# A change to a kernel

A Trainium2 kernel in raw Bass. Each change is traced through the code before it is run; then its result is given, and at the end why.

## The inputs

From the reference program:

~~~python
D_MODEL = 1024
BATCH = 1
SEQ = 256
DEPTH = 2
CHUNK = 64
MEM_LEN = 256
POOL_GROUPS = 4
POOL_WINDOWS = (2, 4, 8, 16)
POOL_WIDTH = D_MODEL // 2
POOL_GC = POOL_WIDTH // POOL_GROUPS
N_HEADS = 8
HEAD_DIM = 64
ATTN_WIDTH = N_HEADS * HEAD_DIM
IDX_HEADS = 8
IDX_DIM = 64
TOPK_MAX = 256
Q_BLOCK = 128
ATTN_SCALE = HEAD_DIM ** -0.5
IDX_W_SCALE = (IDX_DIM ** -0.5) * (IDX_HEADS ** -0.5)
MEM_HEADS = 4
MEM_HEAD_DIM = 128
MEM_WIDTH = MEM_HEADS * MEM_HEAD_DIM
MEM_SCALE = MEM_HEAD_DIM ** -0.5
N_BRANCH = 3
REL_BUCKETS = 32
REL_MAX_DIST = 1024
EPS = 1e-6
NEG = -1e30
IN_SPLITS = (POOL_WIDTH, POOL_WIDTH,
             ATTN_WIDTH, ATTN_WIDTH, ATTN_WIDTH, ATTN_WIDTH,
             IDX_HEADS * IDX_DIM, IDX_DIM, IDX_HEADS,
             MEM_WIDTH, MEM_WIDTH,
             N_BRANCH * D_MODEL)
IN_COLS = sum(IN_SPLITS)
DEPTH_2 = 1
N_META = 16
META_PAD = (-N_META) % CHUNK
DN_HEADS = 8
DN_DK = 128
DN_DV = 128
DN_QK = DN_HEADS * DN_DK
DN_VW = DN_HEADS * DN_DV
def setup_inputs(seed=0):
    out = dict(first_inputs(seed))
    for name, value in second_inputs(seed + 1).items():
        if name != "x":
            out[name + "_2"] = value
    return out
def setup_inputs(seed=0):
    import zlib
    import numpy as np
    out = dict(_drawn_inputs(seed))
    spreads = {}
    factors = {'pool_scale': 4.281,
     'mem_norm_g': 8.0,
     'norm1_w_2': 2.824,
     'dn_norm_w_2': 37.203,
     'norm2_w_2': 13.901,
     'final_norm_w_2': 8.267}
    for name, (base, spread) in spreads.items():
        noise = np.random.default_rng([zlib.crc32(name.encode()), seed]).standard_normal(out[name].shape)
        drawn = base * np.exp(spread * noise) if base else spread * noise
        out[name] = __import__('jax').numpy.asarray(drawn.astype(out[name].dtype))
    for name, factor in factors.items():
        out[name] = (out[name] * factor).astype(out[name].dtype)
    return out
~~~

## The kernel

This version passes the check below. Parts that the changes do not touch are left out, as marked.

~~~python
import math
from contextlib import ExitStack
import numpy as np
import concourse.bass as bass
from concourse import mybir
from concourse.alu_op_type import AluOpType as ALU
ACT = mybir.ActivationFunctionType
AX = mybir.AxisListType.X
F32 = mybir.dt.float32
F32R = mybir.dt.float32r
BF16 = mybir.dt.bfloat16
P = 128
D = 1024
KT = D // P
S = 256
NM = 16
T = NM + S
LAYERS = 2
HEADS, HD = 8, 64
TOPK = 64
MHEADS = 4
POOLG = 4
POOL_WINDOWS = (2, 4, 8, 16)
PAD = 8
ATTN_SCALE = HD ** -0.5
IDX_W_SCALE = (HD ** -0.5) * (HEADS ** -0.5)
MEM_SCALE = P ** -0.5
EPS = 1e-6
NEG = -1e30
TAKEN = -3e38
SLOTS = 4
BLK = KT * P
AHEAD = 2
MEM_GROUPS = 4
LAYER_GROUPS = 20
ACT_EVACS = 60
DVE_EVACS = 20
G_NORM, G_MEM, G_POOL, G_FINAL = 0, 16, 32, 40
G_NORM1, G_NORM2, G_FINAL2, G_DN = 48, 56, 64, 72
G_CONV, G_SC = 73, 73 + 24 * 5
G_COLS = G_SC + 8 * 3
DN = 8
C = 64
STEPS = 5
TP = STEPS * C
PADS = TP - T
FT = 22
C2_COLS = 6 * P + 13 * C
LEVELS = 6
G2 = MEM_GROUPS + LAYERS * LAYER_GROUPS
G_U, G_BR, G_WO, G_GU, G_DOWN = G2 + 6, G2 + 18, G2 + 22, G2 + 24, G2 + 35
E2 = 4 * MEM_GROUPS + LAYERS * ACT_EVACS
D2 = LAYERS * DVE_EVACS
FILL = {"start": (0, 1), "kv": (2,), "state": (3,), 0: (4,), 2: (5,), 3: (6,), 4: (7,), 5: (8,), 6: (9,), 7: (10,), 8: (11,),
        9: (12,), 10: (13,), 11: (14,), "new": (15,)}
DN_SCALE = P ** -0.5
UNITS = 8
PRE = 2
GATE_STEPS = STEPS - 1
def build(nc, a, out):
    with ExitStack() as ctx:
        def sb(name, shape, dt=F32, scope=ctx):
            return scope.enter_context(nc.sbuf_tensor(name, shape, dt))
        def sem(name):
            return ctx.enter_context(nc.semaphore(name))
        stream_ps = [ctx.enter_context(nc.psum_tensor(f"stream_ps{s}", [P, 512], F32)) for s in range(SLOTS)]
        free_ps = [ctx.enter_context(nc.psum_tensor(f"free_ps{i}", [P, 512], F32)) for i in range(4)]
        xT = sb("xT", [P, KT, T])
        h_hi = sb("h_hi", [P, KT, T], F32R)
        h_lo = sb("h_lo", [P, KT, T], F32R)
        wide = sb("wide", [P, KT, T])
# ... lines 72 to 76 left out
        ident, ones = cst[:, 0:P], cst[:, P:2 * P]
# ... lines 78 to 80 left out
        eps_col = sb("eps_col", [P, 1])
# ... lines 82 to 84 left out
            bias = sb("bias", [P, HEADS, S], scope=one)
# ... lines 86 to 126 left out
        with ExitStack() as two:
# ... lines 128 to 133 left out
            with ExitStack() as dn:
                qkvT = sb("qkvT", [P, 3, DN, TP], scope=dn)
                decay = sb("decay", [P, STEPS * DN, C], scope=dn)
                with ExitStack() as conv:
                    st_raw = sb("st_raw", [P, SLOTS, T + 4], scope=conv)
                    k_sq = sb("k_sq", [P, DN, T], scope=conv)
                    beta_strict = sb("beta_strict", [P, STEPS * DN, C], scope=conv)
                    wba = sb("wba", [P, KT, 4 * DN], scope=conv)
                    adt = sb("adt", [P, 2 * DN], scope=conv)
                    beta_t, dt_u, sp, log_decay = (sb(n, [P, STEPS, DN], scope=conv) for n in ("beta_t", "dt_u", "sp", "log_decay"))
                    exg = sb("exg", [P, 5, STEPS, DN], scope=conv)
                    gcol = sb("gcol", [P, STEPS * DN], scope=conv)
                    ea = sb("ea", [P, DN], scope=conv)
                lvl = sb("lvl", [P, 4, DN, C], scope=dn)
                n1 = [sb(f"n1_{m}", [P, 2, 4, C], scope=dn) for m in range(1, LEVELS - 1)]
# ... lines 149 to 162 left out
        h32p = oT
# ... lines 164 to 169 left out
        tri, tri_swap, after, rows_f, rows_b, same = (mat(i) for i in range(6))
# ... lines 171 to 174 left out
        hi_ready, lo_ready, blk_done, act_evac, dve_evac = (
            sem(n) for n in ("hi_ready", "lo_ready", "blk_done", "act_evac", "dve_evac"))
        sq_ready, ss_ready, rstd_ready, n32_ready, nhi_ready, nlo_ready = (
            sem(n) for n in ("sq_ready", "ss_ready", "rstd_ready", "n32_ready", "nhi_ready", "nlo_ready"))
# ... lines 179 to 184 left out
            sem(n) for n in ("qk_staged", "v_staged", "logit_done", "max_ready", "exp_ready", "prob_ready",
                             "softT_done", "softT_ready", "pv_done", "pv_used"))
        pads_ready, pooled_ready, mixed_done, mixed_used, y_ready = (
            sem(n) for n in ("pads_ready", "pooled_ready", "mixed_done", "mixed_used", "y_ready"))
        part_used, mhi_ready, mlo_ready = (sem(n) for n in ("part_used", "mhi_ready", "mlo_ready"))
        stored = sem("stored")
        c2_in, wba_in, ba_done, th_ready, u_ready, ewu_ready, g_ready, gsum_done, gsum_ready, scal_ready = (
            sem(n) for n in ("c2_in", "wba_in", "ba_done", "th_ready", "u_ready", "ewu_ready", "g_ready", "gsum_done",
                             "gsum_ready", "scal_ready"))
        gd_ready, e_done, e_used, e_ready, expe_ready, decay_ready = (
            sem(n) for n in ("gd_ready", "e_done", "e_used", "e_ready", "expe_ready", "decay_ready"))
        zeros_ready, conv_done, silu_ready, l2sq_ready, l2_done, l2_used, l2rs_ready, l2_ready, x_out, x_back = (
            sem(n) for n in ("zeros_ready", "conv_done", "silu_ready", "l2sq_ready", "l2_done", "l2_used", "l2rs_ready", "l2_ready", "x_out", "x_back"))
        dn_staged, dnv_staged, kkq_done, kkq_used, l_ready, lvl_ready, at_ready, vk_done, vk_used, vT_used, vdec_ready, ks_done, r_ready = (
# ... lines 199 to 207 left out
        held = sem("held")
# ... lines 209 to 213 left out
        def split_hi(act, G, s):
            act.wait_ge(w_in[s], 16 * (G + 1))
            act.wait_ge(blk_done, 4 * G + s + 1)
            nc.scalar.activation(w_hi[s][:, :, :], raw[:, s, :].rearrange("p (k n) -> p k n", k=KT),
                                 ACT.Copy).then_inc(hi_ready, 1)
        def split_lo(dve, G, s):
            dve.wait_ge(hi_ready, 4 * G + s + 1)
            nc.vector.tensor_tensor(w_lo[s][:, :, :], raw[:, s, :].rearrange("p (k n) -> p k n", k=KT),
                                    w_hi[s][:, :, :].bitcast(F32), ALU.subtract).then_inc(lo_ready, 1)
        def ahead(split, eng, G, s):
            split(eng, G + (s + AHEAD) // SLOTS, (s + AHEAD) % SLOTS)
        def mm3(ps, l_hi, l_lo, r_hi, r_lo, first, last):
            nc.tensor.matmul(ps, l_hi, r_hi, start=first, stop=False)
            nc.tensor.matmul(ps, l_hi, r_lo, start=False, stop=False)
            return nc.tensor.matmul(ps, l_lo, r_hi, start=False, stop=last)
        def block_cols(pe, G, s, free, free_at, r_hi, r_lo, parts=None):
            pe.wait_ge(lo_ready, 4 * G + s + 1 + SLOTS)
            pe.wait_ge(free, free_at)
            n = r_hi.shape[-1]
            for k in range(KT):
                if parts and k % 4 == 0:
                    pe.wait_ge(parts[0], parts[1] + k // 4)
                mm = mm3(stream_ps[s][:, 0:n], w_hi[s][:, k, :], w_lo[s][:, k, :], r_hi[:, k, :], r_lo[:, k, :],
                         k == 0, k == KT - 1)
            mm.then_inc(blk_done, 1)
        def block_rows(pe, G, s, free, free_at, l_hi, l_lo):
            pe.wait_ge(lo_ready, 4 * G + s + 2 + SLOTS)
            pe.wait_ge(free, free_at + 1)
            for t in range(2):
                for k in range(KT):
                    tok = slice(t * P, (t + 1) * P)
                    mm = mm3(stream_ps[s][:, t * S:(t + 1) * S].rearrange("p (j n) -> p j n", j=2), l_hi[:, k, tok], l_lo[:, k, tok],
                             w_hi_all[:, s:s + 2, k, :], w_lo_all[:, s:s + 2, k, :], k == 0, k == KT - 1)
            mm.then_inc(blk_done, 2)
        def evac(act, G, s, dst, func=ACT.Copy, scale=1.0):
            act.wait_ge(blk_done, 4 * G + s + 1 + SLOTS)
            n = dst.shape[-1] if len(dst.shape) == 2 else dst.shape[-1] * dst.shape[-2]
            src = stream_ps[s][:, 0:n]
            if len(dst.shape) == 3:
                src = src.rearrange("p (t n) -> p t n", n=dst.shape[-1])
            nc.scalar.activation(dst, src, func, scale=scale).then_inc(act_evac, 1)
        def evac_rows(act, G, s, dst):
            act.wait_ge(blk_done, 4 * G + s + 1 + SLOTS)
            src = stream_ps[s - s % 2][:, :].rearrange("p (t j n) -> p t j n", t=2, j=2)[:, :, s % 2, :]
            nc.scalar.activation(dst, src, ACT.Copy).then_inc(act_evac, 1)
# ... lines 259 to 261 left out
        def rstd_of(act, i, n):
            act.wait_ge(ss_ready, i + 1)
            nc.scalar.activation(rstd[:, 0:n], free_ps[0][:, 0:n], ACT.Ln, bias=eps_col[:, 0:1], scale=1.0 / D)
            nc.scalar.drain()
            nc.scalar.activation(rstd[:, 0:n], rstd[:, 0:n], ACT.Exp, scale=-0.5).then_inc(rstd_ready, 1)
        def sum_squares(pe, sq, i, sq_at):
            n = sq.shape[-1]
            for k in range(KT):
                pe.wait_ge(sq_ready, sq_at + k + 1)
                mm = nc.tensor.matmul(free_ps[0][:, 0:n], ones, sq[:, k, :], start=k == 0, stop=k == KT - 1)
            mm.then_inc(ss_ready, 1)
        def scale_rows(dve, dst, src, gain, half, ready):
            n = src.shape[-1]
            for k in range(4 * half, 4 * half + 4):
                op = nc.vector.scalar_tensor_tensor(out=dst[:, k, :], in0=src[:, k, :], scalar=gain(k),
                                                    in1=rstd[:, 0:n], op0=ALU.mult, op1=ALU.mult)
            op.then_inc(ready, 1)
        def gain_col(base, l=0):
            return lambda k: gains[:, bass.ds(base + KT * l + k, 1)]
        consts_ready = sem("consts_ready")
        @block.sync
        def _(sp):
            with sp.Fori(0, a["groups"]) as G:
                for s in range(SLOTS):
                    sp.wait_ge(lo_ready, 4 * G + s + 1)
                    sp.dma_start(raw[:, s, :], a["stream"][4 * G + s]).then_inc(w_in[s], 16)
            for s in range(AHEAD):
                sp.wait_ge(lo_ready, 4 * a["groups"] + s + 1)
                sp.dma_start(raw[:, s, :], a["stream"][4 * a["groups"] + s]).then_inc(w_in[s], 16)
            sp.wait_ge(stored, 32)
        @block.gpsimd
        def _(pool):
# ... lines 294 to 346 left out
            for zeros in (st_raw[:, :, 0:2], st_raw[:, :, T + 2:], h32p[:, :, 0:PADS], qkvT[:, :, :, 0:PADS], cx[:, :, 0:1], cx[:, :, T + 1:]):
                op = nc.gpsimd.memset(zeros, 0.0)
            op.then_inc(zeros_ready, 1)
            nc.gpsimd.memset(state[:, :, :, :], 0.0)
            pool.wait_ge(c2_in, 16)
            for d in range(2):
                nc.gpsimd.tensor_copy(at[:, d, :, :], eye_c.unsqueeze(1).broadcast_to([P, DN, C]))
            pool.wait_ge(g_ready, 1)
            by_step = lambda x: x.unsqueeze(1).broadcast_to([P, STEPS * DN, C])
            by_col = lambda x: x[:, :, :].rearrange("p t h -> p (t h)").unsqueeze(2).broadcast_to([P, STEPS * DN, C])
            nc.gpsimd.tensor_tensor(decay[:, :, :], by_step(tri_c), by_col(log_decay), ALU.mult).then_inc(gd_ready, 1)
            nc.gpsimd.tensor_tensor(beta_strict[:, :, :], by_step(strict), by_col(beta_t), ALU.mult)
            nc.gpsimd.drain()
            nc.gpsimd.tensor_tensor(beta_strict[:, :, :], beta_strict[:, :, :], by_step(upper), ALU.add)
            nc.gpsimd.drain()
            pool.wait_ge(e_used, STEPS)
            nc.gpsimd.tensor_tensor(decay[:, :, :], decay[:, :, :], by_step(sigma), ALU.mult).then_inc(e_ready, 1)
            for i, dst in enumerate((wide, k_sq)):
                pool.wait_ge(silu_ready, i + 1)
                for half in range(2):
                    hs = slice(4 * half, 4 * half + 4)
                    src = qkvT[:, i, hs, PADS:]
                    nc.gpsimd.tensor_tensor(dst[:, hs, :], src, src, ALU.mult).then_inc(l2sq_ready, 1)
                if i == 0:
                    pool.wait_ge(expe_ready, 1)
                    nc.gpsimd.tensor_tensor(decay[:, :, :], decay[:, :, :], beta_strict[:, :, :], ALU.mult).then_inc(decay_ready, 1)
            pool.wait_ge(l2_ready, 2)
            for buffer in n1:
                nc.gpsimd.memset(buffer[:, :, :, :], 0.0)
            with pool.Fori(0, STEPS) as t:
                nc.gpsimd.drain()
                pool.wait_ge(r_ready, 2 * t + 1)
                f, b = bass.ds(C * t, C), bass.ds(C * (STEPS - 1) - C * t, C)
                for slot, src, chunk in ((0, 1, f), (1, 1, b), (2, 0, b), (3, 1, b), (4, 1, f), (5, 0, f)):
# ... lines 381 to 410 left out
        def _(act):
# ... lines 412 to 444 left out
            with act.Fori(0, LAYERS) as l:
                G = G0 + LAYER_GROUPS * l
# ... lines 447 to 537 left out
            act.wait_ge(mlo_ready, 2 * LAYERS)
            act.dma_start(cst2[:, :], a["cst2"]).then_inc(c2_in, 16)
            act.dma_start(wba[:, :, :], a["wba"]).then_inc(wba_in, 16)
            act.dma_start(adt[:, :], a["adt"]).then_inc(wba_in, 16)
            for k in range(KT):
                if k % 4 == 0:
                    act.wait_ge(n32_ready, 2 * LAYERS + k // 4 + 1)
                nc.scalar.activation(wide[:, k, :], xT[:, k, :], ACT.Square).then_inc(sq_ready, 1)
            rstd_of(act, 2 + LAYERS, T)
            act.dma_start(a["x_spill"], xT[:, :, :]).then_inc(x_out, 16)
            def split_norm_hi(at):
                for half in range(2):
                    act.wait_ge(n32_ready, at + half + 1)
                    ks = slice(4 * half, 4 * half + 4)
                    nc.scalar.activation(h_hi[:, ks, :], h32t[:, ks, :], ACT.Copy).then_inc(nhi_ready, 1)
            split_norm_hi(2 * LAYERS + 2)
            act.wait_ge(wba_in, 32)
            nc.scalar.activation(ea[:, :], adt[:, 0:DN], ACT.Exp)
            act.wait_ge(ba_done, 1)
            ba = free_ps[1][:, 0:STEPS * 2 * DN].rearrange("p (t n) -> p t n", t=STEPS)
            nc.scalar.activation(beta_t[:, :, :], ba[:, :, 0:DN], ACT.Tanh, scale=0.5).then_inc(th_ready, 1)
            act.wait_ge(u_ready, 1)
            nc.scalar.activation(sp[:, :, :], sp[:, :, :], ACT.Exp)
            nc.scalar.drain()
            nc.scalar.activation(sp[:, :, :], sp[:, :, :], ACT.Ln, bias=ones[:, 0:1]).then_inc(ewu_ready, 1)
            def qkv_channels(i):
                for n in range(KT):
                    ahead(split_hi, act, G2 + 2 * i + n // SLOTS, n % SLOTS)
                    s = n % SLOTS
                    act.wait_ge(blk_done, SLOTS + 4 * G2 + 8 * i + n + 1)
                    if n >= SLOTS:
                        act.wait_ge(conv_done, 8 * i + n - SLOTS + 1)
                    nc.scalar.activation(st_raw[:, s, 2:T + 2], stream_ps[s][:, 0:T], ACT.Copy)
                    nc.scalar.activation(qkvT[:, bass.ds(i, 1), n, PADS:].rearrange("p a n -> p (a n)"), stream_ps[s][:, 0:T], ACT.Copy,
                                         scale=gains[:, bass.ds(G_CONV + 40 * i + 5 * n + 2, 1)]).then_inc(act_evac, 1)
                act.wait_ge(conv_done, 8 * i + 8)
                act.sem_inc(held, 1)
                qkv = qkvT[:, bass.ds(i, 1), :, PADS:].rearrange("p a h n -> p (a h) n")
                nc.scalar.activation(qkv, qkv, ACT.Silu).then_inc(silu_ready, 1)
            qkv_channels(0)
            act.wait_ge(gsum_done, 1)
            nc.scalar.activation(gcol[:, :], free_ps[2][:, 0:STEPS * DN], ACT.Copy)
            nc.scalar.activation(exg[:, :, :, :], free_ps[2][:, 0:5 * STEPS * DN].rearrange("p (i t h) -> p i t h", i=5, t=STEPS),
                                 ACT.Exp).then_inc(gsum_ready, 1)
            with act.Fori(1, 2) as i:
                qkv_channels(i)
            act.wait_ge(e_ready, 1)
            nc.scalar.activation(decay[:, :, :], decay[:, :, :], ACT.Exp).then_inc(expe_ready, 1)
            with act.Fori(2, 3) as i:
                qkv_channels(i)
            def unit(j, s, G, evacs):
                ahead(split_hi, act, G, s)
                if s in (0, 3):
                    dst = (cx[:, bass.ds(j, 1), 1:T + 1] if s == 0 else sz[:, bass.ds(j, 1), :]).rearrange("p a n -> p (a n)")
                    act.wait_ge(blk_done, SLOTS + 4 * G + s + 1)
                    act.sem_inc(held, 1)
                    nc.scalar.activation(dst, stream_ps[s % 2][:, 0:T], ACT.Copy if s == 0 else ACT.Silu).then_inc(act_evac, 1)
            def gate(n, s, G, evacs):
                ahead(split_hi, act, G, s)
                act.wait_ge(gate_stored, 16 * (n + 1))
                act.wait_ge(blk_done, SLOTS + 4 * G + s + 1)
                act.sem_inc(held, 1)
                nc.scalar.activation(gate_out[:, :], stream_ps[s % 2][:, 0:T], ACT.Tanh, scale=0.5).then_inc(act_evac, 1)
                act.wait_ge(act_evac, SLOTS + evacs + 3 + s)
                act.sem_inc(held, 1)
                act.dma_start(a["gate_spill"][:, bass.ds(n, 1), :].rearrange("p a n -> p (a n)"), gate_out[:, :]).then_inc(gate_stored, 16)
            act.wait_ge(zeros_ready, 1)
            act.wait_ge(x_out, 16)
            for n in range(4):
                act.wait_ge(l2_done, n + 1)
                for h in range(4):
                    op = nc.scalar.activation((wide, k_sq)[n // 2][:, 4 * (n % 2) + h, :], free_ps[h][:, 0:T], ACT.Ln, bias=eps_col[:, 0:1])
                op.then_inc(l2_used, 1)
                if n < 3:
                    unit(0, n, G_U, E2 + 24)
            nc.scalar.drain()
            for sq in (wide, k_sq):
                nc.scalar.activation(sq[:, :, :], sq[:, :, :], ACT.Exp, scale=-0.5).then_inc(l2rs_ready, 1)
            for m in range(3, 4 * PRE):
                unit(m // 4, m % 4, G_U + m // 4, E2 + 24 + 2 * (m // 4))
            act.sem_inc(vk_used, 1)
            act.sem_inc(gate_stored, 16)
            def step(t, gates):
                def fill(block):
                    j, evacs = PRE + t, E2 + 24 + 2 * PRE + 6 * t
                    G = G_U + PRE + 2 * t
                    if block < SLOTS:
                        unit(j, block, G, evacs)
                    elif gates:
                        gate(4 * t + block - SLOTS, block - SLOTS, G + 1, evacs)
                    else:
                        unit(j + 1, block - SLOTS, G + 1, evacs + 2)
                act.wait_ge(su_done, 2 * t + 2)
                act.sem_inc(held, 1)
                nc.scalar.activation(vs[:, :, 0, :], qkvT[:, 2, :, bass.ds(C * t, C)], ACT.Copy)
                nc.scalar.activation(vs[:, :, 1, :], qkvT[:, 2, :, bass.ds(C * (STEPS - 1) - C * t, C)], ACT.Copy).then_inc(dnv_staged, 1)
                for half in range(2):
                    act.wait_ge(vk_done, 2 * t + half + 1)
                    act.wait_ge(su_done, 2 * t + half + 1)
                    nc.scalar.activation(kT_rows[:, 4 * half:4 * half + 4, :], bank[half][2][:, :].rearrange("p (h n) -> p h n", h=4),
                                         ACT.Copy).then_inc(vk_used, 1)
                fill(0)
                fill(1)
                for level in range(1, LEVELS):
                    m = 1 << level
                    for half in range(2):
                        act.wait_ge(n1_done, 12 * t + 2 * level + half + 1)
                        src = bank[half][2][:, 0:2 * C]
                        if level < LEVELS - 1:
                            for d, rows in ((0, slice(0, C)), (1, slice(C, P))):
                                dst = n1[level - 1][rows, half, :, :].rearrange("p h (b i m) -> p (h b) i m", i=2, m=m)[:, :, 1 - d, :]
                                op = nc.scalar.activation(dst, src[rows, :].rearrange("p (n m) -> p n m", m=m), ACT.Copy)
                        else:
                            op = nc.scalar.activation(n1_last[:, half, :, :], src.rearrange("p (h c) -> p h c", h=4), ACT.Copy)
                        op.then_inc(n1_ready, 1)
                    fill(1 + level)
                for half in range(2):
                    hs = slice(4 * half, 4 * half + 4)
                    act.wait_ge(vnew_done, 2 * t + half + 2)
                    for d, rows in ((0, slice(0, C)), (1, slice(C, P))):
                        op = nc.scalar.activation(vo[rows, d, hs, :], bank[half][0][rows, :].rearrange("p (h n) -> p h n", h=4), ACT.Copy)
                    op.then_inc(vnew_ready, 1)
                fill(7)
# ... lines 661 to 697 left out
            def squares(G, D_at):
                with act.Fori(0, 2) as w:
                    for s in range(SLOTS):
                        ahead(split_hi, act, G + w, s)
                        act.wait_ge(dve_evac, SLOTS + D_at + 4 * w + s + 1)
                        act.wait_ge(mlo_ready, 2 * LAYERS + 2)
                        nc.scalar.activation(wide[:, bass.ds(4 * w + s, 1), :], xT[:, bass.ds(4 * w + s, 1), :],
                                             ACT.Square).then_inc(sq_ready, 1)
# ... lines 706 to 731 left out
        def _(dve):
# ... lines 733 to 760 left out
            with dve.Fori(0, LAYERS) as l:
                G = G0 + LAYER_GROUPS * l
# ... lines 763 to 803 left out
                def normalise(i, parts):
                    dve.wait_ge(exp_ready, i)
                    nc.vector.reciprocal(stat[:, 2, :], stat[:, 1, :])
                    nc.vector.drain()
                    for j, cols, c in parts:
                        op = nc.vector.tensor_scalar(soft[:, j, cols], soft[:, j, cols], stat[:, 2, c:c + 1], None, ALU.mult)
                    op.then_inc(prob_ready, 1)
                def split_y(src, dst_hi, dst_lo):
                    nc.vector.drain()
                    nc.vector.tensor_copy(dst_hi, src)
                    nc.vector.drain()
                    return nc.vector.tensor_tensor(dst_lo, src, dst_hi.bitcast(F32), ALU.subtract)
# ... lines 816 to 883 left out
                with dve.Fori(0, 2) as w:
                    for s in range(SLOTS):
                        ahead(split_lo, dve, G + 18 + w, s)
                        dve.wait_ge(blk_done, SLOTS + 4 * (G + 18 + w) + s + 1)
                        xt = xS[:, bass.ds(4 * w + s, 1), :].rearrange("p a n -> p (a n)")
                        nc.vector.tensor_tensor(xt, stream_ps[s][:, 0:S], xt, ALU.add).then_inc(dve_evac, 1)
            dve.wait_ge(rstd_ready, 2 + LAYERS)
            for half in range(2):
                scale_rows(dve, xS, xS, gain_col(G_FINAL), half, n32_ready)
            def split_norm(i, gain, at):
                dve.wait_ge(rstd_ready, i + 1)
                for half in range(2):
                    scale_rows(dve, h32t, xT, gain_col(gain), half, n32_ready)
                for half in range(2):
                    dve.wait_ge(nhi_ready, at + half + 1)
                    ks = slice(4 * half, 4 * half + 4)
                    nc.vector.tensor_tensor(h_lo[:, ks, :], h32t[:, ks, :], h_hi[:, ks, :].bitcast(F32),
                                            ALU.subtract).then_inc(nlo_ready, 1)
            split_norm(2 + LAYERS, G_NORM1, 2 * LAYERS)
            dve.wait_ge(th_ready, 1)
            dve.wait_ge(wba_in, 32)
            ba = free_ps[1][:, 0:STEPS * 2 * DN].rearrange("p (t n) -> p t n", t=STEPS)
            nc.vector.tensor_tensor(dt_u[:, :, :], ba[:, :, DN:], adt[:, DN:].unsqueeze(1).broadcast_to([P, STEPS, DN]), ALU.add)
            nc.vector.drain()
            nc.vector.scalar_tensor_tensor(out=sp[:, :, :], in0=dt_u[:, :, :], scalar=-1.0, in1=dt_u[:, :, :], op0=ALU.mult,
                                           op1=ALU.min).then_inc(u_ready, 1)
            nc.vector.tensor_scalar(beta_t[:, :, :], beta_t[:, :, :], 1.0, 0.5, ALU.add, ALU.mult)
            nc.vector.drain()
            dve.wait_ge(ewu_ready, 1)
            nc.vector.scalar_tensor_tensor(out=sp[:, :, :], in0=dt_u[:, :, :], scalar=0.0, in1=sp[:, :, :], op0=ALU.max, op1=ALU.add)
            nc.vector.drain()
            nc.vector.scalar_tensor_tensor(out=log_decay[:, :, :], in0=sp[:, :, :], scalar=-1.0,
                                           in1=ea[:, :].unsqueeze(1).broadcast_to([P, STEPS, DN]),
                                           op0=ALU.mult, op1=ALU.mult).then_inc(g_ready, 1)
            def qkv_taps(i):
                for n in range(0, KT, 2):
                    for m in (n, n + 1):
                        ahead(split_lo, dve, G2 + 2 * i + m // SLOTS, m % SLOTS)
                    dve.wait_ge(act_evac, SLOTS + E2 + 8 * i + n + 2)
                    for tap in (0, 1, 3, 4):
                        for m in (n, n + 1):
                            acc = qkvT[:, bass.ds(i, 1), m, PADS:].rearrange("p a n -> p (a n)")
                            op = nc.vector.scalar_tensor_tensor(out=acc, in0=st_raw[:, m % SLOTS, tap:tap + T],
                                                                scalar=gains[:, bass.ds(G_CONV + 40 * i + 5 * m + tap, 1)],
                                                                in1=acc, op0=ALU.mult, op1=ALU.add)
                            if tap == 4:
                                op.then_inc(conv_done, 1)
                        if tap < 4:
                            nc.vector.drain()
            dve.wait_ge(zeros_ready, 1)
            qkv_taps(0)
            dve.wait_ge(gsum_ready, 1)
            factor = lambda i, rows=slice(0, P): scal[rows, :, i * DN:(i + 1) * DN]
            f_rows, b_rows = slice(0, C), slice(C, P)
# ... lines 938 to 943 left out
            for i in range(3):
                op = nc.vector.tensor_copy(factor(3 + i), exg[:, 2 + i, :, :])
            op.then_inc(scal_ready, 1)
            for t in range(STEPS):
                steps = slice(t * DN, (t + 1) * DN)
                dve.wait_ge(e_done, t + 1)
                nc.vector.tensor_tensor(decay[:, steps, :], e_bank[t][:, :].rearrange("p (h c) -> p h c", h=DN),
                                        gcol[:, steps].unsqueeze(2).broadcast_to([P, DN, C]), ALU.subtract).then_inc(e_used, 1)
            with dve.Fori(1, 3) as i:
                qkv_taps(i)
            def unit(j, s, G, evacs):
                ahead(split_lo, dve, G, s)
                x = lambda at: cx[:, bass.ds(j, 1), at:at + T].rearrange("p a n -> p (a n)")
                acc = bcv[:, :]
                if s == 1:
                    dve.wait_ge(act_evac, SLOTS + evacs + 1)
                    dve.wait_ge(blk_done, SLOTS + 4 * G + s + 1)
                    nc.vector.tensor_tensor(x(1), stream_ps[s % 2][:, 0:T], x(1), ALU.mult).then_inc(dve_evac, 1)
                if s == 2:
                    nc.vector.drain()
                    nc.vector.tensor_scalar(acc, x(0), gains[:, bass.ds(G_SC + 3 * j, 1)], None, ALU.mult)
                    for tap in (1, 2):
                        nc.vector.drain()
                        nc.vector.scalar_tensor_tensor(out=acc, in0=x(tap), scalar=gains[:, bass.ds(G_SC + 3 * j + tap, 1)], in1=acc,
                                                       op0=ALU.mult, op1=ALU.add)
                    nc.vector.drain()
                    dve.wait_ge(blk_done, SLOTS + 4 * G + s + 1)
                    nc.vector.tensor_tensor(x(1), stream_ps[s % 2][:, 0:T], acc, ALU.mult).then_inc(dve_evac, 1)
            for n in range(4):
                unit(0, n, G_U, E2 + 24)
# ... lines 974 to 986 left out
                def fill(block):
                    j, G, evacs = PRE + t, G_U + PRE + 2 * t, E2 + 24 + 2 * PRE + 6 * t
                    if block < SLOTS:
                        unit(j, block, G, evacs)
                    elif gates:
                        ahead(split_lo, dve, G + 1, block - SLOTS)
                    else:
                        unit(j + 1, block - SLOTS, G + 1, evacs + 2)
# ... lines 995 to 1009 left out
                def right_side(half):
                    hs = slice(4 * half, 4 * half + 4)
                    dve.wait_ge(ks_done, 2 * t + half + 1)
                    for d in range(2):
                        c = (1 + d) * DN + 4 * half
                        nc.vector.tensor_tensor(vo[:, d, hs, :], bank[half][1 - d][:, :].rearrange("p (h n) -> p h n", h=4),
                                                sc[:, c:c + 4].unsqueeze(2).broadcast_to([P, 4, P]), ALU.mult)
                    nc.vector.drain()
                    for d, rows in dirs:
                        op = nc.vector.tensor_tensor(vb[rows, hs, :], vb[rows, hs, :], vo[rows, d, hs, :], ALU.add)
                    op.then_inc(r_ready, 1)
# ... lines 1021 to 1135 left out
        def _(pe):
# ... lines 1137 to 1157 left out
            with pe.Fori(0, LAYERS) as l:
                G = G0 + LAYER_GROUPS * l
                E = 4 * MEM_GROUPS + ACT_EVACS * l
# ... lines 1161 to 1177 left out
                def index_products(h):
                    rows, q = slice(HD * (h % 2), HD * (h % 2) + HD), iqT[:, h // 2, :]
                    nc.tensor.matmul(free_ps[h % 4][:, 0:P], q[rows, 0:P], ikT[rows, 0:P], start=True, stop=True)
                    nc.tensor.matmul(free_ps[h % 4][:, P:3 * P], q[rows, P:S], ikT[rows, :], start=True, stop=True).then_inc(idx_done, 1)
# ... lines 1182 to 1255 left out
                with pe.Fori(0, 3) as br:
                    pe.wait_ge(act_evac, SLOTS + E + ACT_EVACS)
                    pe.wait_ge(mixed_used, l + 2)
                    pe.wait_ge(y_ready, 6 * l + 6)
                    for s in range(SLOTS):
                        pe.wait_ge(lo_ready, 4 * (G + 15 + br) + s + 1 + SLOTS)
                        pe.wait_ge(dve_evac, DVE_EVACS * l + 4 * br + s + 1)
                        for c in range(2):
                            for k in range(4):
# ... lines 1265 to 1272 left out
                        block_cols(pe, G + 18 + w, s, dve_evac, DVE_EVACS * l + 12 + 4 * w + s + 1, hS_hi, hS_lo)
            sum_squares(pe, wideS, 1 + LAYERS, 8 + 8 * LAYERS)
            sum_squares(pe, wide, 2 + LAYERS, 16 + 8 * LAYERS)
            pe.wait_ge(n32_ready, 2 * LAYERS + 4)
            pe.wait_ge(zeros_ready, 1)
            pe.wait_ge(wba_in, 32)
            for t in range(STEPS):
                for d, chunk in ((0, t), (1, STEPS - 1 - t)):
                    for k in range(KT):
                        mm = nc.tensor.matmul(free_ps[1][d * C:(d + 1) * C, t * 2 * DN:(t + 1) * 2 * DN], h32p[:, k, chunk * C:(chunk + 1) * C],
                                              wba[:, k, d * 2 * DN:(d + 1) * 2 * DN], start=k == 0, stop=k == KT - 1)
            mm.then_inc(ba_done, 1)
            pe.wait_ge(dve_evac, SLOTS + D2)
            def qkv(G):
                for s in range(SLOTS):
                    block_cols(pe, G, s, act_evac, E2 + 4 * (G - G2) + s + 1, h_hi, h_lo, (nlo_ready, 2 * LAYERS + 1) if G is G2 and s == 0 else None)
            for w in range(2):
                qkv(G2 + w)
            pe.wait_ge(g_ready, 1)
            pe.wait_ge(c2_in, 16)
            for i, m in enumerate((tri, tri_swap, after, rows_f, rows_b)):
                mm = nc.tensor.matmul(free_ps[2][:, i * STEPS * DN:(i + 1) * STEPS * DN], m,
                                      log_decay[:, :, :].rearrange("p t h -> p (t h)"), start=True, stop=True)
            mm.then_inc(gsum_done, 1)
            pe.wait_ge(gd_ready, 1)
            for t in range(STEPS):
                if t == 3:
                    pe.wait_ge(gsum_ready, 1)
                if t == 4:
                    pe.wait_ge(e_used, 1)
                nc.tensor.matmul(e_bank[t][:, :], same, decay[:, t * DN:(t + 1) * DN, :], start=True, stop=True).then_inc(e_done, 1)
            for w in range(2, 6):
                qkv(G2 + w)
            def unit(j, s, G, evacs, ks=range(KT)):
                if ks[0] == 0:
                    pe.wait_ge(lo_ready, 4 * G + s + 1 + SLOTS)
                    if s in (0, 1, 2):
                        pe.wait_ge(act_evac, SLOTS + evacs + s - 1)
                    if s in (0, 3):
                        pe.wait_ge(dve_evac, SLOTS + D2 + 2 * j + s // 3)
                block_part(s, ks)
            def gate(j, s, G, evacs, ks):
                if ks[0] == 0:
                    pe.wait_ge(lo_ready, 4 * G + s + 1 + SLOTS)
                    if s:
                        pe.wait_ge(act_evac, SLOTS + evacs + s + 1)
                    else:
                        pe.wait_ge(dve_evac, SLOTS + D2 + 2 * j + 2)
                block_part(s, ks)
            def block_part(s, ks):
                for k in ks:
                    mm = mm3(stream_ps[s % 2][:, 0:T], w_hi[s][:, k, :], w_lo[s][:, k, :], h_hi[:, k, :], h_lo[:, k, :],
                             k == 0, k == KT - 1)
                if ks[-1] == KT - 1:
                    mm.then_inc(blk_done, 1)
            pe.wait_ge(e_used, STEPS)
            pe.wait_ge(act_evac, SLOTS + E2 + 24)
            for n in range(4):
                pe.wait_ge(l2sq_ready, n + 1)
                if n:
                    pe.wait_ge(l2_used, n)
                for j in range(4):
                    mm = nc.tensor.matmul(free_ps[j][:, 0:T], ones, (wide, k_sq)[n // 2][:, 4 * (n % 2) + j, :], start=True, stop=True)
                mm.then_inc(l2_done, 1)
                for m in range(n, n + 1 if n < 3 else 4 * PRE):
                    unit(m // 4, m % 4, G_U + m // 4, E2 + 24 + 2 * (m // 4))
            pe.wait_ge(l2_used, 4)
            pe.sem_inc(su_done, 2)
            pe.sem_inc(vnew_done, 1)
            def step(t, gates):
                def filler(place):
                    for n in FILL.get(place, ()):
                        block, ks = n // 2, range(n % 2 * 4, n % 2 * 4 + 4)
                        j, G, evacs = PRE + t, G_U + PRE + 2 * t, E2 + 24 + 2 * PRE + 6 * t
                        if block < SLOTS:
                            unit(j, block, G, evacs, ks)
                        elif gates:
                            gate(j, block - SLOTS, G + 1, evacs, ks)
                        else:
                            unit(j + 1, block - SLOTS, G + 1, evacs + 2, ks)
# ... lines 1353 to 1374 left out
                def state_products(half):
                    pe.wait_ge(kkq_used, 2 * t + half + 1)
                    pe.wait_ge(vT_used, 2 * t + half + 1)
                    for j, wide_j, _ in heads:
                        h = 4 * half + j
                        nc.tensor.matmul(bank[half][1][:, wide_j], flat(kqs[:, h, 4:6, :]), state[:, 0, h, :], start=True, stop=True)
                        mm = nc.tensor.matmul(bank[half][0][:, wide_j], flat(kqs[:, h, 2:4, :]), state[:, 1, h, :], start=True, stop=True)
                    mm.then_inc(ks_done, 1)
# ... lines 1383 to 1490 left out
def rel_buckets():
    n = np.abs(np.arange(512) - 255)
    pos = np.arange(512) > 255
    large = 8 + (np.log(np.maximum(n, 1).astype(np.float32) / 8) / math.log(128) * 8).astype(np.int32)
    b = np.where(pos, 16, 0) + np.where(n < 8, n, np.minimum(large, 15))
    return (b[None, :] == np.arange(32)[:, None]).astype(np.float32)
def constants_first():
    cst = np.concatenate([np.eye(P), np.ones((P, P))], 1).astype(np.float32)
    rel = np.zeros((P, P + 512), np.float32)
    rel[:, 0:P] = np.eye(P)[::-1]
    rel[0:32, P:] = rel_buckets()
    q, s = np.arange(P)[:, None], np.arange(S)[None, :]
    admit = np.concatenate([np.where(s[:, 0:P] < (q // 64 + 1) * 64, 0.0, NEG),
                            np.where(s < ((q + P) // 64 + 1) * 64, 0.0, NEG)], 1)
    edge = [1.0 / np.minimum(np.arange(16) + 1, w) for w in POOL_WINDOWS]
    admit = np.concatenate([admit, np.broadcast_to(np.concatenate(edge), (P, POOLG * 16))], 1).astype(np.float32)
    return cst, rel, admit
# ... lines 1508 to 1520 left out
def tiles(w, cols):
    w = w[:, cols]
    return w.reshape(w.shape[0] // P, P, -1).transpose(1, 0, 2).reshape(P, -1)
def blocks(w, start, count):
    return [tiles(w, slice(start + P * j, start + P * (j + 1))) for j in range(count)]
def channels(v):
    return v.reshape(-1, P).T
# ... lines 1528 to 1564 left out
def kernel(**inputs):
# ... lines 1566 to 1577 left out
    ba = i["w_in_2"][0][:, 4 * D:4 * D + 4 * DN].reshape(D, 2, 2, DN)
    wba = ba.transpose(0, 2, 1, 3)
# ... lines 1580 to 1595 left out
    a = {n[:-5]: nc.dram_tensor(n, v.shape, F32, kind="ExternalInput").ap() for n, v in arrays.items()}
    a["rel_scratch"] = nc.dram_tensor("rel_scratch", (HEADS, 512), F32, kind="Internal").ap()
    a["x_spill"] = nc.dram_tensor("x_spill", (P, KT, T), F32, kind="Internal").ap()
    a["gate_spill"] = nc.dram_tensor("gate_spill", (P, 2 * KT, T), F32, kind="Internal").ap()
    a["groups"] = (arrays["stream_dram"].shape[0] - AHEAD) // SLOTS
    out = nc.dram_tensor("out", (P, KT, S), F32, kind="ExternalOutput").ap()
# ... lines 1602 to 1605 left out
~~~

## The check

Each version is built for the chip and then run in the instruction-level simulator with its race detector on. The run must end, and the outputs must be finite and agree with the reference within bounds. A version can fail by a data race, a semaphore race, a deadlock, NaN or inf, wrong values, a read of memory that it has not written, or a refusal by the build. The simulator fills memory that was never written with NaN and refuses most reads of bytes that still belong to an earlier tile.

## Change 1, to the kernel above

~~~diff
--- before.py
+++ after.py
@@ -139,6 +139,7 @@
                     k_sq = sb("k_sq", [P, DN, T], scope=conv)
                     beta_strict = sb("beta_strict", [P, STEPS * DN, C], scope=conv)
                     wba = sb("wba", [P, KT, 4 * DN], scope=conv)
+                    baT = sb("baT", [4 * DN, TP], scope=conv)
                     adt = sb("adt", [P, 2 * DN], scope=conv)
                     beta_t, dt_u, sp, log_decay = (sb(n, [P, STEPS, DN], scope=conv) for n in ("beta_t", "dt_u", "sp", "log_decay"))
                     exg = sb("exg", [P, 5, STEPS, DN], scope=conv)
@@ -188,8 +189,8 @@
             sem(n) for n in ("pads_ready", "pooled_ready", "mixed_done", "mixed_used", "y_ready"))
         part_used, mhi_ready, mlo_ready = (sem(n) for n in ("part_used", "mhi_ready", "mlo_ready"))
         stored = sem("stored")
-        c2_in, wba_in, ba_done, th_ready, u_ready, ewu_ready, g_ready, gsum_done, gsum_ready, scal_ready = (
-            sem(n) for n in ("c2_in", "wba_in", "ba_done", "th_ready", "u_ready", "ewu_ready", "g_ready", "gsum_done",
+        c2_in, wba_in, baT_done, baT_ready, ba_done, th_ready, u_ready, ewu_ready, g_ready, gsum_done, gsum_ready, scal_ready = (
+            sem(n) for n in ("c2_in", "wba_in", "baT_done", "baT_ready", "ba_done", "th_ready", "u_ready", "ewu_ready", "g_ready", "gsum_done",
                              "gsum_ready", "scal_ready"))
         gd_ready, e_done, e_used, e_ready, expe_ready, decay_ready = (
             sem(n) for n in ("gd_ready", "e_done", "e_used", "e_ready", "expe_ready", "decay_ready"))
@@ -367,9 +368,8 @@
                     hs = slice(4 * half, 4 * half + 4)
                     src = qkvT[:, i, hs, PADS:]
                     nc.gpsimd.tensor_tensor(dst[:, hs, :], src, src, ALU.mult).then_inc(l2sq_ready, 1)
-                if i == 0:
-                    pool.wait_ge(expe_ready, 1)
-                    nc.gpsimd.tensor_tensor(decay[:, :, :], decay[:, :, :], beta_strict[:, :, :], ALU.mult).then_inc(decay_ready, 1)
+            pool.wait_ge(expe_ready, 1)
+            nc.gpsimd.tensor_tensor(decay[:, :, :], decay[:, :, :], beta_strict[:, :, :], ALU.mult).then_inc(decay_ready, 1)
             pool.wait_ge(l2_ready, 2)
             for buffer in n1:
                 nc.gpsimd.memset(buffer[:, :, :, :], 0.0)
@@ -553,14 +553,16 @@
             split_norm_hi(2 * LAYERS + 2)
             act.wait_ge(wba_in, 32)
             nc.scalar.activation(ea[:, :], adt[:, 0:DN], ACT.Exp)
+            act.wait_ge(baT_done, 1)
+            nc.scalar.activation(baT[:, :], free_ps[1][0:4 * DN, 0:TP], ACT.Copy).then_inc(baT_ready, 1)
             act.wait_ge(ba_done, 1)
-            ba = free_ps[1][:, 0:STEPS * 2 * DN].rearrange("p (t n) -> p t n", t=STEPS)
+            ba = free_ps[2][:, 0:STEPS * 2 * DN].rearrange("p (t n) -> p t n", t=STEPS)
             nc.scalar.activation(beta_t[:, :, :], ba[:, :, 0:DN], ACT.Tanh, scale=0.5).then_inc(th_ready, 1)
             act.wait_ge(u_ready, 1)
             nc.scalar.activation(sp[:, :, :], sp[:, :, :], ACT.Exp)
             nc.scalar.drain()
             nc.scalar.activation(sp[:, :, :], sp[:, :, :], ACT.Ln, bias=ones[:, 0:1]).then_inc(ewu_ready, 1)
-            def qkv_channels(i):
+            def qkv_channels(i, between={}):
                 for n in range(KT):
                     ahead(split_hi, act, G2 + 2 * i + n // SLOTS, n % SLOTS)
                     s = n % SLOTS
@@ -570,21 +572,28 @@
                     nc.scalar.activation(st_raw[:, s, 2:T + 2], stream_ps[s][:, 0:T], ACT.Copy)
                     nc.scalar.activation(qkvT[:, bass.ds(i, 1), n, PADS:].rearrange("p a n -> p (a n)"), stream_ps[s][:, 0:T], ACT.Copy,
                                          scale=gains[:, bass.ds(G_CONV + 40 * i + 5 * n + 2, 1)]).then_inc(act_evac, 1)
+                    if n in between:
+                        between[n]()
+            def silu(i):
                 act.wait_ge(conv_done, 8 * i + 8)
-                act.sem_inc(held, 1)
-                qkv = qkvT[:, bass.ds(i, 1), :, PADS:].rearrange("p a h n -> p (a h) n")
+                qkv = qkvT[:, i, :, PADS:]
                 nc.scalar.activation(qkv, qkv, ACT.Silu).then_inc(silu_ready, 1)
+            def decay_exp():
+                act.wait_ge(e_ready, 1)
+                nc.scalar.activation(decay[:, :, :], decay[:, :, :], ACT.Exp).then_inc(expe_ready, 1)
+            def l2_log(n):
+                act.wait_ge(l2_done, n + 1)
+                for h in range(4):
+                    op = nc.scalar.activation((wide, k_sq)[n // 2][:, 4 * (n % 2) + h, :], free_ps[h][:, 0:T], ACT.Ln, bias=eps_col[:, 0:1])
+                op.then_inc(l2_used, 1)
             qkv_channels(0)
             act.wait_ge(gsum_done, 1)
             nc.scalar.activation(gcol[:, :], free_ps[2][:, 0:STEPS * DN], ACT.Copy)
             nc.scalar.activation(exg[:, :, :, :], free_ps[2][:, 0:5 * STEPS * DN].rearrange("p (i t h) -> p i t h", i=5, t=STEPS),
                                  ACT.Exp).then_inc(gsum_ready, 1)
-            with act.Fori(1, 2) as i:
-                qkv_channels(i)
-            act.wait_ge(e_ready, 1)
-            nc.scalar.activation(decay[:, :, :], decay[:, :, :], ACT.Exp).then_inc(expe_ready, 1)
-            with act.Fori(2, 3) as i:
-                qkv_channels(i)
+            act.wait_ge(zeros_ready, 1)
+            qkv_channels(1, {1: lambda: silu(0)})
+            qkv_channels(2, {1: lambda: silu(1), 3: decay_exp, 5: lambda: l2_log(0), 7: lambda: l2_log(1)})
             def unit(j, s, G, evacs):
                 ahead(split_hi, act, G, s)
                 if s in (0, 3):
@@ -603,18 +612,16 @@
                 act.dma_start(a["gate_spill"][:, bass.ds(n, 1), :].rearrange("p a n -> p (a n)"), gate_out[:, :]).then_inc(gate_stored, 16)
             act.wait_ge(zeros_ready, 1)
             act.wait_ge(x_out, 16)
-            for n in range(4):
-                act.wait_ge(l2_done, n + 1)
-                for h in range(4):
-                    op = nc.scalar.activation((wide, k_sq)[n // 2][:, 4 * (n % 2) + h, :], free_ps[h][:, 0:T], ACT.Ln, bias=eps_col[:, 0:1])
-                op.then_inc(l2_used, 1)
-                if n < 3:
-                    unit(0, n, G_U, E2 + 24)
+            for n in (2, 3):
+                l2_log(n)
+                unit(0, n - 2, G_U, E2 + 24)
             nc.scalar.drain()
             for sq in (wide, k_sq):
                 nc.scalar.activation(sq[:, :, :], sq[:, :, :], ACT.Exp, scale=-0.5).then_inc(l2rs_ready, 1)
-            for m in range(3, 4 * PRE):
+            for m in range(2, 4 * PRE):
                 unit(m // 4, m % 4, G_U + m // 4, E2 + 24 + 2 * (m // 4))
+                if m == 3:
+                    silu(2)
             act.sem_inc(vk_used, 1)
             act.sem_inc(gate_stored, 16)
             def step(t, gates):
@@ -902,7 +909,7 @@
             split_norm(2 + LAYERS, G_NORM1, 2 * LAYERS)
             dve.wait_ge(th_ready, 1)
             dve.wait_ge(wba_in, 32)
-            ba = free_ps[1][:, 0:STEPS * 2 * DN].rearrange("p (t n) -> p t n", t=STEPS)
+            ba = free_ps[2][:, 0:STEPS * 2 * DN].rearrange("p (t n) -> p t n", t=STEPS)
             nc.vector.tensor_tensor(dt_u[:, :, :], ba[:, :, DN:], adt[:, DN:].unsqueeze(1).broadcast_to([P, STEPS, DN]), ALU.add)
             nc.vector.drain()
             nc.vector.scalar_tensor_tensor(out=sp[:, :, :], in0=dt_u[:, :, :], scalar=-1.0, in1=dt_u[:, :, :], op0=ALU.mult,
@@ -949,8 +956,8 @@
                 dve.wait_ge(e_done, t + 1)
                 nc.vector.tensor_tensor(decay[:, steps, :], e_bank[t][:, :].rearrange("p (h c) -> p h c", h=DN),
                                         gcol[:, steps].unsqueeze(2).broadcast_to([P, DN, C]), ALU.subtract).then_inc(e_used, 1)
-            with dve.Fori(1, 3) as i:
-                qkv_taps(i)
+            qkv_taps(1)
+            qkv_taps(2)
             def unit(j, s, G, evacs):
                 ahead(split_lo, dve, G, s)
                 x = lambda at: cx[:, bass.ds(j, 1), at:at + T].rearrange("p a n -> p (a n)")
@@ -1276,18 +1283,21 @@
             pe.wait_ge(n32_ready, 2 * LAYERS + 4)
             pe.wait_ge(zeros_ready, 1)
             pe.wait_ge(wba_in, 32)
+            for k in range(KT):
+                mm = nc.tensor.matmul(free_ps[1][0:4 * DN, 0:TP], wba[:, k, :], h32p[:, k, :], start=k == 0, stop=k == KT - 1)
+            mm.then_inc(baT_done, 1)
+            pe.wait_ge(dve_evac, SLOTS + D2)
+            def qkv(G):
+                for s in range(SLOTS):
+                    block_cols(pe, G, s, act_evac, E2 + 4 * (G - G2) + s + 1, h_hi, h_lo, (nlo_ready, 2 * LAYERS + 1) if G is G2 and s == 0 else None)
+            qkv(G2)
+            pe.wait_ge(baT_ready, 1)
             for t in range(STEPS):
                 for d, chunk in ((0, t), (1, STEPS - 1 - t)):
-                    for k in range(KT):
-                        mm = nc.tensor.matmul(free_ps[1][d * C:(d + 1) * C, t * 2 * DN:(t + 1) * 2 * DN], h32p[:, k, chunk * C:(chunk + 1) * C],
-                                              wba[:, k, d * 2 * DN:(d + 1) * 2 * DN], start=k == 0, stop=k == KT - 1)
+                    mm = nc.tensor.matmul(free_ps[2][d * C:(d + 1) * C, t * 2 * DN:(t + 1) * 2 * DN], baT[:, chunk * C:(chunk + 1) * C],
+                                          ident[0:4 * DN, d * 2 * DN:(d + 1) * 2 * DN], start=True, stop=True)
             mm.then_inc(ba_done, 1)
-            pe.wait_ge(dve_evac, SLOTS + D2)
-            def qkv(G):
-                for s in range(SLOTS):
-                    block_cols(pe, G, s, act_evac, E2 + 4 * (G - G2) + s + 1, h_hi, h_lo, (nlo_ready, 2 * LAYERS + 1) if G is G2 and s == 0 else None)
-            for w in range(2):
-                qkv(G2 + w)
+            qkv(G2 + 1)
             pe.wait_ge(g_ready, 1)
             pe.wait_ge(c2_in, 16)
             for i, m in enumerate((tri, tri_swap, after, rows_f, rows_b)):
@@ -1301,8 +1311,19 @@
                 if t == 4:
                     pe.wait_ge(e_used, 1)
                 nc.tensor.matmul(e_bank[t][:, :], same, decay[:, t * DN:(t + 1) * DN, :], start=True, stop=True).then_inc(e_done, 1)
-            for w in range(2, 6):
-                qkv(G2 + w)
+            def l2_sums(n):
+                pe.wait_ge(l2sq_ready, n + 1)
+                if n:
+                    pe.wait_ge(l2_used, n)
+                for j in range(4):
+                    mm = nc.tensor.matmul(free_ps[j][:, 0:T], ones, (wide, k_sq)[n // 2][:, 4 * (n % 2) + j, :], start=True, stop=True)
+                mm.then_inc(l2_done, 1)
+            qkv(G2 + 2)
+            qkv(G2 + 3)
+            pe.wait_ge(e_used, STEPS)
+            for n in range(2):
+                qkv(G2 + 4 + n)
+                l2_sums(n)
             def unit(j, s, G, evacs, ks=range(KT)):
                 if ks[0] == 0:
                     pe.wait_ge(lo_ready, 4 * G + s + 1 + SLOTS)
@@ -1325,17 +1346,12 @@
                              k == 0, k == KT - 1)
                 if ks[-1] == KT - 1:
                     mm.then_inc(blk_done, 1)
-            pe.wait_ge(e_used, STEPS)
             pe.wait_ge(act_evac, SLOTS + E2 + 24)
-            for n in range(4):
-                pe.wait_ge(l2sq_ready, n + 1)
-                if n:
-                    pe.wait_ge(l2_used, n)
-                for j in range(4):
-                    mm = nc.tensor.matmul(free_ps[j][:, 0:T], ones, (wide, k_sq)[n // 2][:, 4 * (n % 2) + j, :], start=True, stop=True)
-                mm.then_inc(l2_done, 1)
-                for m in range(n, n + 1 if n < 3 else 4 * PRE):
-                    unit(m // 4, m % 4, G_U + m // 4, E2 + 24 + 2 * (m // 4))
+            for n in (2, 3):
+                l2_sums(n)
+                unit(0, n - 2, G_U, E2 + 24)
+            for m in range(2, 4 * PRE):
+                unit(m // 4, m % 4, G_U + m // 4, E2 + 24 + 2 * (m // 4))
             pe.wait_ge(l2_used, 4)
             pe.sem_inc(su_done, 2)
             pe.sem_inc(vnew_done, 1)
~~~

### Trace

**Step 1. The diff in order.**
- New SBUF `baT` [32, 320] F32, 1280 bytes per partition, in scope `conv`.
- New semaphores `baT_done` and `baT_ready`.
- Pool: the multiply of `decay` by `beta_strict` moves after both rounds of squares.
- ACT: waits `baT_done`, copies `free_ps[1][0:32, 0:320]` into `baT`, and then waits `ba_done`. `ba` is now in `free_ps[2]`.
- ACT: `qkv_channels` loses its closing `conv_done` wait and the Silu. `silu(i)`, `decay_exp` and `l2_log` become callbacks placed between channels, and the Foris are unrolled.
- ACT: l2 logs 0 and 1 move into channels 5 and 7 of i=2. Logs 2 and 3 now go with units 0 and 1. `silu(2)` follows unit m=3.
- DVE: `ba` is read from `free_ps[2]`, and the taps are unrolled.
- PE: eight `baT` products, then `qkv(G2)`, then ten small products against `ident` into `free_ps[2]` with `ba_done`, then `qkv(G2 + 1)`.
- PE: `l2_sums(0)` follows `qkv(G2 + 4)` and `l2_sums(1)` follows `qkv(G2 + 5)`. The rest follow with the units.

**Step 2. Operands of the new products.** `wba[:, k, :]` is [128, 32] and `h32p[:, k, :]` supplies the moving columns. The output is `free_ps[1][0:32, 0:320]`, 1280 bytes, inside one 2 KiB bank. The second set contracts over 32 partitions: stationary `baT[:, chunk*64 : +64]`, moving `ident[0:32, d*16 : +16]`, output on 64 partitions at 0 or 64, columns t*16. For d=1 the identity columns 16..31 pick rows 16..31 of `baT`, the d=1 part of `wba`. The values match the old ones in layout. `h32p = oT` has its declaration left out; the old slices reached column 320, so that width exists. The shapes are legal.

**Step 3. Order around `st_raw`, whose closing wait was removed.** Does channel n=0 of i=1 overwrite slot 0 while DVE still reads channel 4 of i=0? ACT now has no `conv_done` wait there. It does wait `blk_done` for block 4(G2+2)+0. PE needs that block's `lo_ready` first, and DVE makes that split in `qkv_taps(0)` at n=6 (m=6: (6%4+2)//4 = 1 group on, slot 0). That follows the last taps of channels 4 and 5 in DVE's queue. The Trainium skill gives VectorE a strict FIFO queue and describes the next op as normally held until the pipe is empty, while warning that this DRAIN is no visibility fence for a read after write. Here the hazard is a write after DVE's reads, and the later increment comes after those reads. Slot 1 is the same. Slots 2 and 3 come after `silu(0)`, which waits `conv_done` 8. For i=2 the same lines close it with 16. No fault here.

**Step 4. ACT and PE around the l2 work.** Could `l2_log(0)` after channel 5 of i=2 block its own producer? PE does `qkv(G2+4)` (channels 0..3), `l2_sums(0)`, then `qkv(G2+5)`. ACT reaches channel 5 only when PE has passed `l2_sums(0)`. That one needs `l2sq_ready` 1, which needs `silu(0)`, issued in i=1. `l2_log(1)` comes after channel 7; `l2_sums(1)` needs `l2_used` 1, already given at channel 5. There is no cycle. Pool's `e_used` wait is met by DVE before `qkv_taps(1)`.

**Step 5. The start of the second part: who waits on `ba_done`?** ACT's queue, in order, is `baT_done`, the copy with `baT_ready`, `act.wait_ge(ba_done, 1)`, Tanh with `th_ready`, `u_ready`, the two `sp` activations, and only then `qkv_channels(0)`. PE's queue is `baT_done`, `dve_evac`, `qkv(G2)`, `baT_ready`, the ten products, `ba_done`. So `ba_done` now requires all four blocks of `qkv(G2)`. Can these run without ACT?

Each block waits `lo_ready >= 4*G + s + 1 + SLOTS`. With G2 = 4 + 2*20 = 44 the values are 181, 182, 183 and 184 for s = 0, 1, 2, 3. Splits run two blocks ahead (`AHEAD = 2`). The last trip of DVE's layer loop, l=1, w=1, calls `ahead(split_lo, dve, G + 18 + w, s)`. At s=2 and s=3 that splits group G+20, slots 0 and 1. With G at the second layer, G+20 is G2. This takes `lo_ready` to 181 and 182.

**Step 6. Who gives 183?** The next split, G2 slot 2, is `ahead(split_lo, ...)` at m=0 in `qkv_taps(0)`, with `ahead(split_hi, ...)` at n=0 in `qkv_channels(0)`. Between the layer loop and those, the printed code of ACT and DVE has no other split. Lines 447 to 537 of ACT are left out, but they end before `act.wait_ge(mlo_ready, 2 * LAYERS)`. A split of slot 2 there would repeat the one in `qkv_channels(0)`, and DVE's printed tail has none.

DVE waits `th_ready` 1, `ewu_ready` 1 and `zeros_ready` before `qkv_taps(0)`. `th_ready` comes from ACT's Tanh, behind `ba_done`. ACT's `split_hi` for slot 2 is also behind `ba_done`.

**Step 7. Following it to the end.** PE block s=0 passes: `lo_ready` 181, `act_evac` E2+1 against the earlier total SLOTS+E2, and `nlo_ready` from `split_norm`, which needs `rstd_ready` and `nhi_ready`. Block s=1 passes with 182. Block s=2 waits for 183. That needs DVE's split, which needs `th_ready`, which needs `ba_done`, which PE issues after block s=3. ACT can finish the `baT` copy, but PE never reaches `pe.wait_ge(baT_ready, 1)`. The old order issued `ba_done` before any `qkv` block and so had no such cycle. The SP queue cannot help: it only loads `raw` and does not raise `lo_ready`.

**Step 8. Remaining places.** `free_ps[2]` is rewritten by the sums only after `g_ready`, which follows both readers of `ba`. `silu(2)` and Pool's moved multiply lie beyond the stall. The added 1280 bytes of `baT` sit in scope `conv`; the SBUF total around that scope cannot be formed from the printed lines.

**Step 9. Forecast.** The cycle of step 7 does not depend on the schedule: PE stands at block G2 s=2, ACT at `ba_done`, DVE at `th_ready`. Nothing printed earlier shows a race or a refusal. The run should stop in a deadlock.

Verdict before the run: it deadlocks (chance of passing: 3 in 100).

### Result

The version deadlocked.

~~~text
DeadlockException: Deadlock detected!
simulate(): machine quiescent with 9 timeline(s) still parked — deadlock:
  Core 0: DVE waits for ACT, ACT waits for PE, PE waits for DVE.
  The program has branches, so an instruction said to be still to come may never run.
  Core 0: DVE is stuck at I-3303 (EventSemaphore, just before kernel.py:913): th_ready (Sem163) is 0 and must be >= 1. ACT I-1405 (Activation, kernel.py:560) would add 1, but ACT is stuck at it.
  Core 0: ACT is stuck at I-1405 (Activation, kernel.py:560): ba_done (Sem162) is 0 and must be >= 1. PE I-6500 (Matmult, kernel.py:1297) would add 1, but comes 59 instructions after I-6439, where PE is stuck.
  Core 0: PE is stuck at I-6439 (EventSemaphore, just before kernel.py:227): lo_ready (Sem113) is 182 and must be >= 183. DVE I-3315 (TensorTensor, kernel.py:222) would add 1, but comes 10 instructions after I-3303, where DVE is stuck; 79 more instructions would add to it.
  Core 0: PL is stuck at I-271 (TensorTensor, kernel.py:358): g_ready (Sem166) is 0 and must be >= 1. DVE I-3312 (TensorScalarPtr, kernel.py:922) would add 1, but comes 8 instructions after I-3303, where DVE is stuck.
  Core 0: SP is stuck at I-9665 (FusedRegOps, just before kernel.py:288): lo_ready (Sem113) is 182 and must be >= 183. DVE I-3315 (TensorTensor, kernel.py:222) would add 1, but comes 10 
~~~

## Trying a fix

Step 7 found this cycle. At line 227 PE has `lo_ready` 182 and needs 183 for slot 2 of `qkv(G2)`; DVE's split waits for `th_ready`, and ACT's Tanh for `ba_done`. The repair keeps blocks 0 and 1 before the ten products and runs 2 and 3 after them.

~~~diff
--- before.py
+++ after.py
@@ -1288,8 +1288,8 @@
             mm.then_inc(baT_done, 1)
             pe.wait_ge(dve_evac, SLOTS + D2)
-            def qkv(G):
-                for s in range(SLOTS):
+            def qkv(G, slots=range(SLOTS)):
+                for s in slots:
                     block_cols(pe, G, s, act_evac, E2 + 4 * (G - G2) + s + 1, h_hi, h_lo, (nlo_ready, 2 * LAYERS + 1) if G is G2 and s == 0 else None)
-            qkv(G2)
+            qkv(G2, range(AHEAD))
             pe.wait_ge(baT_ready, 1)
             for t in range(STEPS):
@@ -1298,4 +1298,5 @@
                                           ident[0:4 * DN, d * 2 * DN:(d + 1) * 2 * DN], start=True, stop=True)
             mm.then_inc(ba_done, 1)
+            qkv(G2, range(AHEAD, SLOTS))
             qkv(G2 + 1)
             pe.wait_ge(g_ready, 1)
~~~

Blocks 0 and 1 need only `lo_ready` 181 and 182, both already given, so PE reaches `ba_done` and releases ACT and DVE. Block order and every count stay the same. The risk is in what the stall hid: the reordered Silu and l2 work, the late `silu(2)` before the copies into `vs`, and left-out readers of the reused memory. The printed waits appear to order these. Chance of passing: 80 in 100.

The patched version failed with a data race.

~~~text
RaceCondition: Single-core race (core 0)
WRITE(n1_3) without proper synchronization with prior op READ(beta_strict) which is Pool instruction #122, but this WRITE is only synchronized with Pool instructions through #121.
Prior Instruction I-285 :  PL TensorTensor wait:S[expe_ready]>=1 out=[dt.float32@decay_set:[[2560, 128], [1, 2560]]] in=[dt.float32@decay_set:[[2560, 128], [1, 2560]], dt.float32@beta_strict_set:[[2560, 128], [1, 2560]]] op=AluOpType.mult  update:S[decay_ready]++1
Current Instruction I-289 :  PL Memset out=[dt.float32@n1_3_set:[[512, 128], [1, 512]]] mode=Const constant=0 
~~~

### A second try, on top of the first

The first cause was right and its cycle is gone; a fault that it hid now shows. Pool's memset of `n1_3` (I-289) writes bytes that `beta_strict` held, while Pool's multiply, instruction #122, may still be reading them. `pool.wait_ge(l2_ready, 2)` covers Pool only through #121, the last square: `l2sq_ready` leads through `l2_done` and the l2 work to `l2_ready`. The change moved the multiply behind both rounds of squares, so no later `l2sq_ready` increment vouches for it. A drain before the memsets would order Pool alone. Other engines that reuse scope `conv` after the l2 work likely leaned on the same chain, so the multiply goes back before the second round. That undoes only the faulty line; the rest of the change stays.

~~~diff
--- before.py
+++ after.py
@@ -369,6 +369,7 @@
                     src = qkvT[:, i, hs, PADS:]
                     nc.gpsimd.tensor_tensor(dst[:, hs, :], src, src, ALU.mult).then_inc(l2sq_ready, 1)
-            pool.wait_ge(expe_ready, 1)
-            nc.gpsimd.tensor_tensor(decay[:, :, :], decay[:, :, :], beta_strict[:, :, :], ALU.mult).then_inc(decay_ready, 1)
+                if i == 0:
+                    pool.wait_ge(expe_ready, 1)
+                    nc.gpsimd.tensor_tensor(decay[:, :, :], decay[:, :, :], beta_strict[:, :, :], ALU.mult).then_inc(decay_ready, 1)
             pool.wait_ge(l2_ready, 2)
             for buffer in n1:
~~~

The third and fourth `l2sq_ready` increments again follow the multiply, so `l2_ready` 2 orders the memsets after it. No cycle arises: ACT gives `expe_ready` at channel 3 of i=2, and `l2_sums(0)` and `l2_sums(1)` need only `l2sq_ready` 1 and 2, from the first round. Remaining risk: `silu(2)` now comes after the ACT drain, and readers of `qkvT` in left-out lines may lack an order. Chance of passing: 82 in 100.

The patched version passed the check.

The patched version passes: both printed faults are cured, and no further one showed (it was not run on a chip). The first patch, run alone, lifted the stall. Restoring the multiply's place gives up that reordering: Pool's second round of squares again waits for `expe_ready`. A drain on Pool before the memsets would have covered the reported pair and kept the reordering. That other engines leaned on the same chain is a guess at left-out lines, untested.

## Why change 1 failed

The first fault is decided by the code: each engine's queue is in order, and splits run `AHEAD = 2` blocks ahead, so only two blocks of G2 can run before ACT and DVE move on. Before the change PE issued `ba_done` ahead of any `qkv` block, which needed no further split. A chip would hang too, since the debugging page of the Trainium skill names an unsatisfiable set of semaphore waits as a cause of hangs (not run).

The second fault has its own rule: the check lets bytes of scope `conv` be written again only when a wait or a drain covers their last reader, and it does not take program order on Pool for that. The GPSIMD page of the Trainium skill says that consecutive Pool instructions are no barrier between different Q7 cores. Here the multiply and the memset both cover all 128 partitions, so each core reads and then overwrites its own 16 partitions. The hazard on that page therefore does not by itself show that a chip would go wrong on this pair; the race detector's rule decides it. Before the change the multiply stood ahead of increments that `l2_ready` rests on, so the wait before the memsets covered it without naming it.

The trace in hindsight. Steps 5 to 7 decided the first result: the values 181 to 184, the two slots already split, and the loop from PE to DVE to ACT and back. Step 6 leaned partly on left-out ACT lines; the count in the message settles that no earlier split exists.

Steps 3 and 4 concern code beyond the stall. The first result could not test them; the patched version runs that code and shows no race or deadlock there. Step 8 set Pool's moved multiply aside as beyond the stall, and that was where the second fault lay. Listing what each later wait on `l2_ready` had covered would have found it. The build accepted the version, so `baT` fits.

To carry over. When a producer's increment is moved behind a group of streamed blocks, count how many of those blocks are already split ahead (here two), and check whether the split of the next block waits, through any engine, on that same increment. When a reader is moved later, check that the waits before its bytes are reused still cover it.
